# A change to a kernel

A Trainium2 kernel in Tile for eight cores. Each change is traced through the code before it is run; then its result is given, and at the end why.

## The inputs

From the reference program:

~~~python
D_MODEL = 1024
BATCH = 1
SEQ = 512
DEPTH = 2
HEAD_DIM = 64
Q_BLOCK = 128
ROPE_THETA = 10000.0
NORM_EPS = 1e-6
A_HEADS = 4
A_V_DIM = 2 * HEAD_DIM
B_HEADS = 8
B_PATTERNS = ((128, 1), (512, 4), (2048, 16))
C_HEADS = 4
C_NOPE_DIM = 64
C_ROPE_DIM = 32
C_V_DIM = 128
C_Q_RANK = 384
C_KV_RANK = 256
D_HEADS = 4
D_HEAD_DIM = 128
MIX_WIDTH = A_HEADS * A_V_DIM + B_HEADS * HEAD_DIM
EVEN_WIDTHS = (A_HEADS * 2 * HEAD_DIM, A_HEADS * 2 * HEAD_DIM, A_HEADS * A_V_DIM,
               B_HEADS * HEAD_DIM, B_HEADS * HEAD_DIM, B_HEADS * HEAD_DIM)
ODD_WIDTHS = (C_Q_RANK, C_KV_RANK, C_ROPE_DIM,
              D_HEADS * D_HEAD_DIM, D_HEADS * D_HEAD_DIM, D_HEADS * D_HEAD_DIM)
EVEN_IN = 3072
ODD_IN = 2208
D_FF = 2816
CONV_WIDTH = 3
N_EVEN = (DEPTH + 1) // 2
N_ODD = DEPTH // 2
kernel_name = "hybrid_diff_dilated_mla_stickbreak_trunk"
_drawn_inputs = setup_float32
def setup_float32(seed: int = 0) -> dict:
    key = jax.random.key(0)
    ks = iter(jax.random.split(key, 32))
    def dense(shape, fan_in):
        return jax.random.normal(next(ks), shape, jnp.float32) * (fan_in ** -0.5)
    def gain(shape):
        return 1.0 + 0.02 * jax.random.normal(next(ks), shape, jnp.float32)
    def small(shape, std):
        return std * jax.random.normal(next(ks), shape, jnp.float32)
    return {
        "x": jax.random.normal(next(ks), (BATCH, SEQ, D_MODEL), jnp.float32),
        "mix_norm_g": gain((DEPTH, D_MODEL)),
        "ffn_norm_g": gain((DEPTH, D_MODEL)),
        "final_norm_g": gain((D_MODEL,)),
        "ab_w_in": dense((N_EVEN, D_MODEL, EVEN_IN), D_MODEL),
        "a_lambda_q1": small((N_EVEN, HEAD_DIM), 0.1),
        "a_lambda_k1": small((N_EVEN, HEAD_DIM), 0.1),
        "a_lambda_q2": small((N_EVEN, HEAD_DIM), 0.1),
        "a_lambda_k2": small((N_EVEN, HEAD_DIM), 0.1),
        "a_subln_g": gain((N_EVEN, A_V_DIM)),
        "ab_w_out": dense((N_EVEN, MIX_WIDTH, D_MODEL), MIX_WIDTH),
        "cd_w_in": dense((N_ODD, D_MODEL, ODD_IN), D_MODEL),
        "c_q_norm_g": gain((N_ODD, C_Q_RANK)),
        "c_w_uq": dense((N_ODD, C_Q_RANK, C_HEADS * (C_NOPE_DIM + C_ROPE_DIM)), C_Q_RANK),
        "c_kv_norm_g": gain((N_ODD, C_KV_RANK)),
        "c_w_ukv": dense((N_ODD, C_KV_RANK, C_HEADS * (C_NOPE_DIM + C_V_DIM)), C_KV_RANK),
        "cd_w_out": dense((N_ODD, MIX_WIDTH, D_MODEL), MIX_WIDTH),
        "ffn_w_up": dense((DEPTH, D_MODEL, 2 * D_FF), D_MODEL),
        "ffn_conv_w": dense((DEPTH, CONV_WIDTH, D_FF), CONV_WIDTH),
        "ffn_conv_b": small((DEPTH, D_FF), 0.01),
        "ffn_w_down": dense((DEPTH, D_FF, D_MODEL), D_FF),
    }
def setup_float32(seed=0):
    import zlib
    import numpy as np
    out = dict(_drawn_inputs(seed))
    spreads = {}
    factors = {'ffn_norm_g': 2.963,
     'final_norm_g': 2.995,
     'a_lambda_q1': 8.0,
     'a_subln_g': 4.072,
     'c_q_norm_g': 8.0,
     'c_kv_norm_g': 8.0,
     'ffn_conv_b': 8.0}
    for name, (base, spread) in spreads.items():
        noise = np.random.default_rng([zlib.crc32(name.encode()), seed]).standard_normal(out[name].shape)
        drawn = base * np.exp(spread * noise) if base else spread * noise
        out[name] = __import__('jax').numpy.asarray(drawn.astype(out[name].dtype))
    for name, factor in factors.items():
        out[name] = (out[name] * factor).astype(out[name].dtype)
    return out
def setup_inputs():
    return {k: jnp.asarray(v).astype(jnp.bfloat16) for k, v in setup_float32(0).items()}
~~~

## The kernel

This version passes the check below. Parts that the changes do not touch are left out, as marked.

~~~python
import numpy as np
import concourse.bass as bass
from concourse import mybir
ALL = ("core_a", "core_b", "hbm")
F32 = mybir.dt.float32
BF = mybir.dt.bfloat16
FP16 = mybir.dt.float16
AF = mybir.ActivationFunctionType
OP = mybir.AluOpType
AX = mybir.AxisListType
G = [list(range(8))]
NEG = -60000.0
def input_shard_spec():
    return {
        "x": (None, ALL, None),
        "ffn_conv_w": (None, None, ALL),
        "ffn_conv_b": (None, ALL),
        "ffn_w_down": (None, ALL, None),
    }
def _rope(seq, dim):
    inv = 10000.0 ** (-np.arange(0, dim, 2, dtype=np.float32) / dim)
    ang = np.arange(seq, dtype=np.float32)[:, None] * inv[None, :].astype(np.float32)
    return np.cos(ang).T, np.sin(ang).T
def _perm(n, half):
    m = np.zeros((n, n), np.float32)
    for b in range(0, n, 2 * half):
        for i in range(half):
            m[b + half + i, b + i] = -1.0
            m[b + i, b + half + i] = 1.0
    return m
def _tables():
    c, s = _rope(512, 64)
    cos0 = np.tile(c, (4, 1))
    sin0 = np.tile(s, (4, 1))
# ... lines 35 to 37 left out
    def logw(d):
        w = (d >= 0) * ((d <= 128) * 1.0 + (d % 4 == 0) * 1.0 + (d % 16 == 0) * 1.0)
        return np.where(w > 0, np.log(np.maximum(w, 1.0)), NEG)
# ... lines 41 to 60 left out
        mt = [np.where((kb * 128 + i)[:, None] <= q[None, :], 0.0, NEG) for kb in range(2)]
# ... lines 62 to 66 left out
        sl = slice(64 * r, 64 * r + 64)
# ... lines 68 to 72 left out
def kernel(tc, ins, outs):
# ... lines 74 to 85 left out
    st = contextlib.ExitStack()
    with st:
        cp = st.enter_context(tc.sbuf_pool(name="cp", bufs=1))
        wk = st.enter_context(tc.sbuf_pool(name="wk", bufs=4))
        ps = st.enter_context(tc.psum_pool(name="ps", bufs=6))
        pl = st.enter_context(tc.psum_pool(name="pl", bufs=2))
        def sb(shape, dt, name):
            return cp.tile(shape, dt, name=name)
        def psum(shape, dt=F32, name="pst"):
            return ps.tile(shape, dt, name=name, tag="ps")
        def lpsum(shape, dt=F32, name="plt"):
            return pl.tile(shape, dt, name=name, tag="pl")
        def after(inst, on, sync=True):
            if on is not None:
                tc.add_manual_dep(
                    inst.ins,
                    on.ins.name,
                    mybir.DependencyInfo(
                        mybir.DependencyClass.Sync if sync else mybir.DependencyClass.NoSync,
                        mybir.DependencyReason.DATA,
                    ),
                    reason="order",
                )
            return inst
        def load(dst, src, gate=None):
            return after(nc.sync.dma_start(out=dst, in_=src), gate)
        xrow = sb([64, 1024], BF, "xrow")
# ... lines 113 to 115 left out
        identb = tb[:, 0:128]
        perm0 = tb[:, 128:256]
# ... lines 118 to 131 left out
        cos0 = tf[:, 128:640]
        sin0 = tf[:, 640:1152]
        msA = tf[:, 1152:1280]
        mtA = tf[:, 1280:1408]
        msB = tf[:, 1408:1920]
        mtB = tf[:, 1920:2432]
        ntri = tf[:, 2432:2560]
        nones = tf[:, 2560:2688]
        lamv = sb([128, 4, 64], BF, "lamv")
        wo0 = sb([128, 8, 1024], BF, "wo0")
        def load_qkv_rest(gate):
            load(wv0[:, :, 0:128], wab[:, :, bass.ds(head * 128 + 1024, 128)], gate)
            load(wv0[:, :, 128:192], wab[:, :, bass.ds(pid * 64 + 2560, 64)], gate)
            load(tf[:, 0:1152], f16_d[:, 0:1152], gate)
            load(tf[:, 1152:2688], f16_d[:, 1152:2688], gate)
        def small_loads():
            for n_, k_ in enumerate(("a_lambda_q1", "a_lambda_k1", "a_lambda_q2", "a_lambda_k2")):
                yield lamv[:, n_, :], ins[k_][0:1, :].broadcast_to([128, 64])
            yield grow[40:41, :], ins["a_subln_g"][:, :]
            yield grow[16:32, :], ins["ffn_norm_g"].rearrange("l (t p) -> (l t) p", p=128)
            yield grow[32:40, :], ins["final_norm_g"].rearrange("(t p) -> t p", p=128)
            yield grow[41:44, :], ins["c_q_norm_g"].rearrange("l (t p) -> (l t) p", p=128)
            yield grow[44:46, :], ins["c_kv_norm_g"].rearrange("l (t p) -> (l t) p", p=128)
            yield gcv[0:6, :], ins["ffn_conv_w"].rearrange("l j f -> (l j) f")
            yield gcv[6:8, :], ins["ffn_conv_b"][:, :]
        def wo_loads(dst, name):
            src = ins[name][0].rearrange("(t p) n -> p t n", p=128)
            for j in range(4):
                yield dst[:, 2 * j : 2 * j + 2, :], src[:, 2 * j : 2 * j + 2, :]
        ffw = [(sb([128, 8, 704], BF, f"wu{l}"), sb([128, 3, 1024], BF, f"wd{l}")) for l in range(2)]
        def up_loads(l):
            wu = ffw[l][0]
            wup = ins["ffn_w_up"][l].rearrange("(t p) n -> p t n", p=128)
            for c in range(2):
                for j in range(2):
                    yield wu[:, 4 * j : 4 * j + 4, 352 * c : 352 * c + 352], wup[:, 4 * j : 4 * j + 4, bass.ds(pid * 352 + 2816 * c, 352)]
        def down_loads(l):
            wd = ffw[l][1]
            yield wd[:, 0:2, :], ins["ffn_w_down"][l, 0:256].rearrange("(t p) n -> p t n", p=128)
            yield wd[0:96, 2, :], ins["ffn_w_down"][l, 256:352]
        def run_loads(gate, *gens):
            for g in gens:
                for d_, s_ in g:
                    load(d_, s_, gate)
        def mixed(a, b):
            a, b = list(a), list(b)
            for i in range(max(len(a), len(b))):
                yield from a[i : i + 1]
                yield from b[i : i + 1]
        wcd = ins["cd_w_in"][0].rearrange("(t p) n -> p t n", p=128)
        wc = sb([128, 8, 672], BF, "wc")
        wdd = sb([128, 8, 384], BF, "wdd")
        wuq = sb([128, 3, 96], BF, "wuq")
        wkv = sb([128, 2, 192], BF, "wkv")
        th = sb([128, 1280], FP16, "th")
        tck = sb([128, 128], FP16, "tck")
        def wc_loads():
            for j in range(2):
                yield wc[:, 4 * j : 4 * j + 4, :], wcd[:, 4 * j : 4 * j + 4, 0:672]
        def l1_loads():
            for j in range(3):
                yield wdd[:, :, 128 * j : 128 * j + 128], wcd[:, :, bass.ds(head * 128 + (672 + 512 * j), 128)]
            yield tck[:], ck_d[bass.ds(pid, 1), :, :].rearrange("o p f -> (o p) f")
            yield wuq[:], ins["c_w_uq"][0].rearrange("(t p) n -> p t n", p=128)[:, :, bass.ds(head * 96, 96)]
            yield wkv[:], ins["c_w_ukv"][0].rearrange("(t p) n -> p t n", p=128)[:, :, bass.ds(head * 192, 192)]
            yield th[:], hv_d[bass.ds(half, 1), :, :].rearrange("o p f -> (o p) f")
        ones = sb([128, 128], BF, "ones")
        nc.vector.memset(ones[:], 1.0)
        wrm = sb([128, 512], BF, "wrm")
        nc.gpsimd.memset(wrm[:], 1.0)
        eps = sb([128, 1], F32, "eps")
        nc.vector.memset(eps[:], 1e-6)
        one1 = sb([128, 1], F32, "one1")
        nc.vector.memset(one1[:], 1.0)
        nc.scalar.preload_act_table_set("natural_log_exp_and_others")
        st.enter_context(tc.manual_schedule(engines={mybir.EngineType.Activation, mybir.EngineType.PE}))
        hAG = [[sb([128, 4, 8, 64], FP16, f"hAG{i}_{p}") for p in range(2)] for i in range(2)]
        recA = sb([128, 8, 64], FP16, "recA")
        recB = sb([128, 8, 64], FP16, "recB")
        cAG = sb([128, 6, 8, 64], FP16, "cAG")
        recC = sb([128, 8, 32], FP16, "recC")
        recD = sb([128, 8, 32], FP16, "recD")
        recF = [sb([128, 8, 2, 64], FP16, f"recF{p}") for p in range(4)]
        shared = [t for a in hAG for t in a] + [recA, recB, cAG, recC, recD] + recF
        cc = st.enter_context(tc.collective(replica_groups=G, shared_outs=[t[:] for t in shared], sems=23))
        semi = iter(cc.sems)
        def send(dst, src, **kw):
            s = next(semi)
            inc = cc.remote_dma_broadcast_einops(dst[:], src, remote_sem=s, **kw)
            cc.wait_inc(s, inc, acquire=[dst[:]])
        def allgather(dst, src, pat):
            send(dst, src, repeat=pat)
        def alltoall(dst, src, pat):
            send(dst, src, rearrange=pat)
        def mm(o_, l_, r_, start, stop):
            nc.tensor.matmul(o_, l_, r_, start=start, stop=stop, skip_group_check=True)
        def warm(n, rhs=None):
            r_ = wrm[:] if rhs is None else rhs
            w = 1
            for d_ in r_.shape[1:]:
                w *= d_
            pw = psum([128, w], name="pw")
            for _ in range(n):
                mm(pw[:], ones[:], r_, True, True)
        warm(6)
        gt = sb([128, 46], F32, "gt")
        pg = psum([128, 16], BF)
        nc.tensor.transpose(pg[:], grow[0:16, :], identb[0:16, 0:16])
        nc.vector.tensor_copy(gt[:, 0:16], pg[:])
        gcw = sb([128, 3, 8], F32, "gcw")
        gsub = sb([128, 1], F32, "gsub")
        nlam = sb([128, 1], F32, "nlam")
        def convw(l, j, pc):
            return gcw[:, pc, 3 * l + j : 3 * l + j + 1]
        def convb(l, pc):
            return gcw[:, pc, 6 + l : 7 + l]
        def small_params():
            pg = psum([128, 46], BF)
            nc.tensor.transpose(pg[:], grow[:, :], identb[0:46, 0:46])
            nc.vector.tensor_copy(gt[:, 16:46], pg[:, 16:46])
            pcv = psum([128, 3, 8], BF)
            for pc in range(3):
                w = 128 if pc < 2 else 96
                nc.tensor.transpose(pcv[0:w, pc, :], gcv[:, 128 * pc : 128 * pc + w], identb[0:8, 0:8])
            nc.vector.tensor_copy(gcw[:, 0:2, :], pcv[:, 0:2, :])
            nc.vector.tensor_copy(gcw[0:96, 2, :], pcv[0:96, 2, :])
            nc.vector.tensor_scalar(gsub[:], gt[:, 40:41], 0.8, None, OP.mult)
            lp = sb([128, 2, 64], F32, "lp")
            ls = sb([128, 2], F32, "ls")
            lvv = lamv[:].rearrange("p (a b) f -> p a b f", b=2)
            nc.vector.tensor_tensor(lp[:], lvv[:, :, 0, :], lvv[:, :, 1, :], OP.mult)
            nc.vector.tensor_reduce(ls[:], lp[:], AX.X, OP.add)
            le = sb([128, 2], F32, "le")
            nc.scalar.activation(le[:], ls[:], AF.Exp)
            nc.vector.tensor_tensor(nlam[:], le[:, 1:2], le[:, 0:1], OP.subtract)
            nc.vector.tensor_scalar(nlam[:], nlam[:], -0.2, None, OP.add)
        def rstd_of(sq_list, n, width, tag):
            pm = psum([128, width])
            for k, s_ in enumerate(sq_list):
                mm(pm[:], ones[:], s_, k == 0, k == len(sq_list) - 1)
            return rstd_fin(pm, n, width)
        def rstd_fin(pm, n, width):
            ln = wk.tile([128, width], F32, name="ln", tag="s")
            nc.scalar.activation(ln[:], pm[:], AF.Ln, bias=eps[:], scale=1.0 / n)
            rs = wk.tile([128, width], F32, name="rs", tag="s")
            nc.scalar.activation(rs[:], ln[:], AF.Exp, scale=-0.5)
            return rs
        last = [None]
        class Norm:
            def __init__(self, gcol, name, hdt=FP16):
                self.gcol, self.name = gcol, name
                self.sq = wk.tile([128, 8, 64], BF, name="sq", tag="b")
                self.xg = wk.tile([128, 8, 64], F32, name="xg", tag="f")
                self.h = sb([128, 8, 64], hdt, name)
                self.pm = lpsum([128, 64], name="pm") if False else psum([128, 64], name="pm")
                self.first = True
            def part(self, xt, a, b):
                nc.scalar.activation(self.sq[:, a:b, :], xt[:, a:b, :], AF.Square)
                g_ = gt[:, self.gcol + a : self.gcol + b].unsqueeze(2).broadcast_to([128, b - a, 64])
                nc.vector.tensor_tensor(self.xg[:, a:b, :], xt[:, a:b, :], g_, OP.mult)
            def sums(self, a, b):
                for t in range(a, b):
                    mm(self.pm[:], ones[:], self.sq[:, t, :], self.first, t == 7)
                    self.first = False
            def finish(self, i=None):
                rs = rstd_fin(self.pm, 1024, 64)
                for p in range(2):
                    sl = slice(4 * p, 4 * p + 4)
                    last[0] = nc.vector.tensor_tensor(self.h[:, sl, :], self.xg[:, sl, :], rs[:].unsqueeze(1).broadcast_to([128, 4, 64]), OP.mult)
                    if i is not None:
                        allgather(hAG[i % 2][p], self.h[:, sl, :], "R p t c -> S p t R c")
                return self.h
        def gathered(i):
            return lambda kt: hAG[i % 2][kt // 4][:, kt % 4, :, :].rearrange("p r c -> p (r c)")
        xT = sb([128, 8, 64], F32, "xT0")
        n0 = Norm(0, "h0")
        for p in range(2):
            px = psum([128, 4, 64], BF)
            for t in range(4):
                tt = 4 * p + t
                nc.tensor.transpose(px[:, t, :], xrow[:, 128 * tt : 128 * tt + 128], identb[0:64, 0:64])
            nc.vector.tensor_copy(xT[:, 4 * p : 4 * p + 4, :], px[:])
        warm(3)
        for p in range(2):
            n0.part(xT, 4 * p, 4 * p + 4)
            n0.sums(4 * p, 4 * p + 4)
        h0 = n0.finish(0)
        h0f = h0[:].rearrange("p t c -> p (t c)")
        warm(4)
        warm(8, h0f)
        load_qkv_rest(last[0])
        def ffn(l, xt, nrm, i, pre1, nxt):
            wu, wd = ffw[l]
            h = nrm.finish(i)
            hk = gathered(i)
            nc.scalar.preload_act_table_set("silu_and_others")
            warm(3)
            warm(6, h[:].rearrange("p t c -> p (t c)"))
            ws = [128, 128, 96]
            pgs = [psum([128, 512], name="pgt") for _ in range(3)]
            for p in range(2):
                for pc in range(3):
# ... lines 334 to 336 left out
            for pc in range(3):
                w = ws[pc]
                pgt = pgs[pc]
                t2 = wk.tile([128, 512], F32, name="t2", tag="f")
                g_ = nc.scalar.activation(t2[0:w, :], pgt[0:w, :], AF.Identity, bias=convb(l, pc)[0:w], scale=convw(l, 2, pc)[0:w])
                if pc == 0:
                    pre1(g_)
                nc.vector.scalar_tensor_tensor(t2[0:w, 1:512], pgt[0:w, 0:511], convw(l, 1, pc)[0:w], t2[0:w, 1:512], OP.mult, OP.add)
                nc.vector.scalar_tensor_tensor(t2[0:w, 2:512], pgt[0:w, 0:510], convw(l, 0, pc)[0:w], t2[0:w, 2:512], OP.mult, OP.add)
                sil.append(t2)
            acts = []
            for pc in range(3):
                w = ws[pc]
                s_ = sb([128, 512], FP16, f"sl{pc}")
                nc.scalar.activation(s_[0:w, :], sil[pc][0:w, :], AF.Silu)
                pvt = lpsum([128, 512], name="pvt")
                for kt in range(8):
                    mm(pvt[0:w, :], wu[:, kt, 352 + 128 * pc : 352 + 128 * pc + w], hk(kt), kt == 0, kt == 7)
                a_ = sb([128, 512], FP16, f"ac{pc}")
                nc.vector.tensor_tensor(a_[0:w, :], s_[0:w, :], pvt[0:w, :], OP.mult)
                acts.append(a_)
            xn = sb([128, 8, 64], F32, f"xf{l}")
# ... lines 359 to 378 left out
            for q in range(4):
                sl = slice(2 * q, 2 * q + 2)
                pr = psum([128, 2, 64], name="pr")
                for r in range(8):
                    mm(pr[:], identb, recF[q][:, r, :, :], r == 0, r == 7)
                nc.vector.tensor_tensor(xn[:, sl, :], xt[:, sl, :], pr[:], OP.add)
                nxt.part(xn, 2 * q, 2 * q + 2)
                if q:
                    nxt.sums(2 * q - 2, 2 * q)
            nxt.sums(6, 8)
            return xn
        def wout(xt, first, second, nxt, perm):
            xn = sb([128, 8, 64], F32, nxt.name + "x")
            pys = [lpsum([128, 4, 64], name="py") for _ in range(2)]
            for n_, terms in enumerate((first, second)):
                for p in range(2):
                    for t in range(4):
                        for k, (w_, r_) in enumerate(terms):
                            mm(pys[p][:, t, :], w_[:, 512 * p + 128 * t : 512 * p + 128 * t + 128], r_, n_ == 0 and t == 0 and k == 0, n_ == 1 and k == len(terms) - 1)
                    if n_ == 1:
                        sl = slice(4 * p, 4 * p + 4)
                        if perm:
                            nc.vector.tensor_tensor(
                                xn[:, sl, :].rearrange("p t (c h) -> p t h c", h=2),
                                xt[:, sl, :].rearrange("p t (c h) -> p t h c", h=2),
                                pys[p][:].rearrange("p t (h c) -> p t h c", h=2),
                                OP.add,
                            )
                        else:
                            nc.vector.tensor_tensor(xn[:, sl, :], xt[:, sl, :], pys[p][:], OP.add)
                        nxt.part(xn, 4 * p, 4 * p + 4)
            nxt.sums(0, 8)
            return xn
        hk = gathered(0)
        pq = lpsum([128, 512])
        pk = lpsum([128, 512])
        for p in range(2):
            for kt in range(4 * p, 4 * p + 4):
                mm(pq[:], wq0[:, kt, :], hk(kt), kt == 0, kt == 7)
            for kt in range(4 * p, 4 * p + 4):
                mm(pk[:], wk0[:, kt, :], hk(kt), kt == 0, kt == 7)
        def rope_a(pin, sc, np_, w):
            raw = wk.tile([128, w], FP16, name="raw", tag="b")
            last[0] = nc.scalar.activation(raw[0:np_, :], pin, AF.Copy, scale=sc)
            return raw
        def rope_b(raw, cos, sin, perm, np_, w, name):
            prt = psum([128, w])
            mm(prt[0:np_, :], perm, raw[0:np_, :], True, True)
            res = sb([128, w], FP16, name)
            nc.vector.tensor_tensor(res[0:np_, :], raw[0:np_, :], cos, OP.mult)
            u = wk.tile([128, w], FP16, name="u", tag="b")
            nc.vector.tensor_tensor(u[0:np_, :], prt[0:np_, :], sin, OP.mult)
            nc.vector.tensor_tensor(res[0:np_, :], res[0:np_, :], u[0:np_, :], OP.add)
            return res
        vall = sb([128, 4, 256], FP16, "vall")
        def vproj(s_):
            pv = psum([128, 192])
            for kt in range(8):
                mm(pv[:], hk(kt)[:, 128 * s_ : 128 * s_ + 128], wv0[:, kt, :], kt == 0, kt == 7)
            nc.scalar.copy(vall[:, s_, 0:192], pv[:])
            nc.vector.tensor_copy(vall[:, s_, 192:256], pv[:, 128:192])
        qraw = rope_a(pq[:], 0.125, 128, 512)
        run_loads(last[0], mixed(list(wo_loads(wo0, "ab_w_out")) + list(up_loads(0)), small_loads()))
        kraw = rope_a(pk[:], 1.0, 128, 512)
        vproj(0)
        qT = rope_b(qraw, cos0, sin0, perm0, 128, 512, "qT0")
        vproj(1)
        kT = rope_b(kraw, cos0, sin0, perm0, 128, 512, "kT0")
        vproj(2)
        vproj(3)
        def soft_finish(po, pden, w, name):
            ln = wk.tile([128, w], F32, name="lnd", tag="f")
            nc.scalar.activation(ln[:], pden, AF.Ln)
            rd = wk.tile([128, w], F32, name="rd", tag="f")
            nc.scalar.activation(rd[:], ln[:], AF.Exp, scale=-1.0)
            o_ = sb([128, w], FP16, name)
            last[0] = nc.vector.tensor_tensor(o_[:], po, rd[:], OP.mult)
            return o_
        class Att:
            def __init__(self, r0, ms, mt, voff, name, isA):
                self.rows, self.ms, self.mt, self.voff, self.name, self.isA = slice(r0, r0 + 64), ms, mt, voff, name, isA
                self.dg = sb([128, 512], BF, "dg" + name)
                self.ets = []
            def S(self, qb):
                n = (qb + 1) * 128
                S = psum([128, 512])
                mm(S[:, 0:n], qT[self.rows, qb * 128 : qb * 128 + 128], kT[self.rows, 0:n], True, False)
                if self.isA:
                    mm(S[:, n - 128 : n], identh, self.ms, False, True)
                else:
                    mm(S[:, 0:n], identh, self.ms[:, 512 - n : 512], False, True)
                nm = wk.tile([128, 1], F32, name="nm")
                nc.vector.tensor_reduce(nm[:], S[:, 0:n], AX.X, OP.max, negate=True)
                nc.vector.tensor_scalar(self.dg[:, qb * 128 : qb * 128 + 128], identb, nm[:], None, OP.mult)
            def T(self, kb):
                n = (4 - kb) * 128
                T = psum([128, 512])
                mm(T[:, 0:n], kT[self.rows, kb * 128 : kb * 128 + 128], qT[self.rows, kb * 128 : 512], True, False)
                if self.isA:
                    mm(T[:, 0:128], identh, self.mt, False, False)
                else:
                    mm(T[:, 0:n], identh, self.mt[:, 0:n], False, False)
                mm(T[:, 0:n], ones[:], self.dg[:, kb * 128 : 512], False, True)
                e = sb([128, n], FP16, f"e{self.name}{kb}")
                nc.scalar.activation(e[:], T[:, 0:n], AF.Exp)
                self.ets.append((kb, e))
            def PV(self, mk):
                self.po = mk([128, 512])
                self.pden = mk([128, 512])
                for n_, (kb, e) in enumerate(self.ets):
                    mm(self.po[:, kb * 128 : 512], vall[:, kb, self.voff : self.voff + 128], e[:], n_ == 0, n_ == 3)
                    mm(self.pden[:, kb * 128 : 512], ones[:], e[:], n_ == 0, n_ == 3)
            def fin(self):
                return soft_finish(self.po[:], self.pden[:], 512, "o" + self.name)
        A = Att(0, msA, mtA, 0, "A", True)
        B = Att(64, msB, mtB, 128, "B", False)
        for qb in range(4):
            A.S(qb)
        for qb in range(4):
            B.S(qb)
        for kb in range(4):
            A.T(kb)
        for kb in range(2):
            B.T(kb)
        A.PV(lpsum)
        oA = A.fin()
        alltoall(recA, oA[:], "R p (S c) -> S p R c")
        for kb in range(2, 4):
            B.T(kb)
        B.PV(psum)
        small_params()
        oB = B.fin()
        alltoall(recB, oB[:], "R p (S c) -> S p R c")
        d = sb([128, 4, 64], F32, "dcomb")
        rav = recA[:].rearrange("p (h c) f -> p h c f", c=2)
        g_ = nc.vector.scalar_tensor_tensor(d[:], rav[:, :, 1, :], nlam[:], rav[:, :, 0, :], OP.mult, OP.add)
        sqd = sb([128, 256], BF, "sqd")
        nc.scalar.activation(sqd[:], d[:].rearrange("p h f -> p (h f)"), AF.Square)
        warm(4)
        rs = rstd_of([sqd[:]], 128, 256, "d")
        oa = sb([128, 4, 64], FP16, "oa")
        nc.vector.scalar_tensor_tensor(oa[:].rearrange("p h f -> p (h f)"), d[:].rearrange("p h f -> p (h f)"), gsub[:], rs[:], OP.mult, OP.mult)
        ob = sb([128, 4, 64], FP16, "ob")
        rbv = recB[:].rearrange("p (h c) f -> p h c f", c=2)
        g_ = nc.vector.tensor_copy(ob[0:64], rbv[0:64, :, 0, :])
        nc.scalar.copy(ob[64:128], rbv[64:128, :, 1, :])
        run_loads(g_, down_loads(0), wc_loads())
        warm(4, oB[:])
        n1 = Norm(16, "hf0")
        x1 = wout(
            xT,
            [(wo0[:, k, :], oa[:, k, :]) for k in range(4)],
            [(wo0[:, 4 + k, :], ob[:, k, :]) for k in range(4)],
            n1,
            False,
        )
        wo1 = sb([128, 8, 1024], BF, "wo0")
        n2 = Norm(8, "h2")
        x2 = ffn(0, x1, n1, 1, lambda g_: run_loads(g_, l1_loads(), up_loads(1), down_loads(1)), n2)
        h2 = n2.finish(2)
        hk = gathered(2)
        ct = sb([128, 6, 64], FP16, "ct")
        nc.gpsimd.memset(ct[:, 5, :], 0.0)
        pc_ = psum([128, 5, 64])
        pk5 = psum([128, 64])
        for m in range(5):
            for kt in range(8):
                mm(pc_[:, m, :], wc[:, kt, 128 * m : 128 * m + 128], h2[:, kt, :], kt == 0, kt == 7)
        for kt in range(8):
            mm(pk5[64:96, :], wc[:, kt, 640:672], h2[:, kt, :], kt == 0, kt == 7)
        csq = sb([128, 5, 64], BF, "csq")
        nc.scalar.activation(csq[:], pc_[:], AF.Square)
        krr = sb([96, 64], FP16, "krr")
        nc.gpsimd.memset(krr[:], 0.0)
        nc.scalar.copy(krr[64:96, :], pk5[64:96, :])
        rq = rstd_of([csq[:, m, :] for m in range(3)], 384, 64, "cq")
        rk = rstd_of([csq[:, m, :] for m in range(3, 5)], 256, 64, "ck")
        for m in range(5):
            nc.vector.scalar_tensor_tensor(ct[:, m, :], pc_[:, m, :], gt[:, 41 + m : 42 + m], (rq if m < 3 else rk)[:], OP.mult, OP.mult)
        pkp = psum([128, 64])
        mm(pkp[0:96, :], perm1, krr[:], True, True)
        kt1 = sb([128, 64], F32, "kt1")
        kt2 = sb([128, 64], F32, "kt2")
        nc.vector.tensor_tensor(kt1[64:96, :], krr[64:96, :], tck[64:96, 0:64], OP.mult)
        nc.vector.tensor_tensor(kt2[64:96, :], pkp[64:96, :], tck[64:96, 64:128], OP.mult)
        nc.vector.tensor_tensor(ct[64:96, 5, :], kt1[64:96, :], kt2[64:96, :], OP.add)
        allgather(cAG, ct[:], "R p t c -> S p t R c")
        pdq = psum([128, 512])
        pdk = psum([128, 512])
# ... lines 568 to 576 left out
        vD = sb([128, 4, 128], FP16, "vD")
        def vdproj(s_):
            pv = psum([128, 128])
            for kt in range(8):
                mm(pv[:], hk(kt)[:, 128 * s_ : 128 * s_ + 128], wdd[:, kt, 256:384], kt == 0, kt == 7)
            (nc.scalar.copy if s_ % 2 else nc.vector.tensor_copy)(vD[:, s_, :], pv[:])
# ... lines 583 to 590 left out
        for kb in (2, 3, 0, 1):
# ... lines 592 to 594 left out
        for j in (1, 0):
            w = 256 if j == 0 else 128
            zc = wk.tile([128, 2, w], F32, name="zc", tag="f")
# ... lines 598 to 618 left out
        for s_ in range(4):
# ... lines 620 to 622 left out
        def zcum(kb):
            zt = zz[kb // 2][:, kb % 2, :]
            mm(zt, ntri, sp[kb // 2][:, kb % 2, :], False, True)
            for k2 in range(kb + 1, 4):
                s2 = sp[k2 // 2][:, k2 % 2, :]
                if kb // 2 == k2 // 2:
                    mm(zt, nones, s2, False, True)
                else:
                    mm(zt[:, 128:256], nones, s2, False, True)
        for kb in (3, 2, 1, 0):
            zcum(kb)
        dgC = sb([128, 256], BF, "dgC")
        for t in range(2):
            n = 256 * (t + 1)
            S = psum([128, 512])
            mm(S[:, 0:n], qC[0:96, 128 * t : 128 * t + 128], kCf[0:96, 0:n], True, False)
            mm(S[:, n - 256 : n], identh, mr1, False, True)
            nm = wk.tile([128, 1], F32, name="nm")
            nc.vector.tensor_reduce(nm[:], S[:, 0:n], AX.X, OP.max, negate=True)
            nc.vector.tensor_scalar(dgC[:, 128 * t : 128 * t + 128], identb, nm[:], None, OP.mult)
        for j in (1, 0):
            nc.scalar.activation(aT[j][:], zz[j][:], AF.Exp)
        poD = psum([128, 256])
        for n_, kb in enumerate((0, 1, 2, 3)):
            mm(poD[:, 0:256] if kb < 2 else poD[:, 128:256], vD[:, kb, :], aT[kb // 2][:, kb % 2, :], n_ == 0, n_ == 3)
        oD = sb([128, 256], FP16, "oD")
        nc.scalar.copy(oD[:], poD[:])
        alltoall(recD, oD[:], "R p (S c) -> S p R c")
        TT = [psum([128, 2, 256]), psum([128, 2, 128])]
        eC = [sb([128, 2, 256], FP16, "eC0"), sb([128, 2, 128], FP16, "eC1")]
        for kb in range(4):
            tt = TT[kb // 2][:, kb % 2, :]
            qs = slice(0, 256) if kb < 2 else slice(128, 256)
            mm(tt, kCf[0:96, kb * 128 : kb * 128 + 128], qC[0:96, qs], True, False)
            mm(tt[:, 0:128], identh, mt1[kb % 2], False, False)
            mm(tt, ones[:], dgC[:, qs], False, True)
        for j in range(2):
            nc.scalar.activation(eC[j][:], TT[j][:], AF.Exp)
        poC = psum([128, 256])
        pdC = psum([128, 256])
        for kb in range(4):
            qs = slice(0, 256) if kb < 2 else slice(128, 256)
            mm(poC[:, qs], vC[:, kb, :], eC[kb // 2][:, kb % 2, :], kb == 0, kb == 3)
            mm(pdC[:, qs], ones[:], eC[kb // 2][:, kb % 2, :], kb == 0, kb == 3)
        oC = soft_finish(poC[:], pdC[:], 256, "oC")
        alltoall(recC, oC[:], "R p (S c) -> S p R c")
        n3 = Norm(24, "hf1")
        x3 = wout(
            x2,
            [(wo1[:, 4 + k, :], recD[:, 2 * k : 2 * k + 2, :]) for k in range(4)],
            [(wo1[:, k, :], recC[:, 2 * k : 2 * k + 2, :]) for k in range(4)],
            n3,
            True,
        )
        n4 = Norm(32, "yT", BF)
        x4 = ffn(1, x3, n3, 3, lambda g_: None, n4)
        yT = n4.finish()
        pf = psum([128, 4, 128], BF)
        for t in range(8):
            p0 = 64 * (t // 4)
            nc.tensor.transpose(pf[p0 : p0 + 64, t % 4, :], yT[:, t, :], identb)
        yr = sb([128, 512], BF, "yr")
        nc.vector.tensor_copy(yr[:], pf[:].rearrange("p t c -> p (t c)"))
        ov = out[0].rearrange("(r s) (h g f) -> g h s r f", s=64, h=2, g=2)
        for g in range(2):
            ya = hAG[0][g]
            yv = ya[:].rearrange("p t r c -> p (t r c)").bitcast(BF).rearrange("p (r f) -> p r f", r=8)
            s_ = next(semi)
            inc = cc.remote_dma_broadcast_einops(yv, yr[:, 256 * g : 256 * g + 256], remote_sem=s_, repeat="R p f -> S p R f")
            cc.wait_inc(s_, inc, acquire=[ya[:]])
            nc.sync.dma_start(out=ov[g, 0], in_=yv[0:64])
            nc.scalar.dma_start(out=ov[g, 1], in_=yv[64:128])
~~~

## The check

Each version is built for the chip and then run in the instruction-level simulator with its race detector on. The run must end, and the outputs must be finite and agree with the reference within bounds. A version can fail by a data race, a semaphore race, a deadlock, NaN or inf, wrong values, a read of memory that it has not written, or a refusal by the build. The simulator fills memory that was never written with NaN and refuses most reads of bytes that still belong to an earlier tile. Tile gives a tile its slot at its first write; tiles of one tag take their slots in the order in which the code first writes them, while other ready work may be reordered; a deadlock over slots is found when the kernel is built. The race detector takes semaphore waits and drains, with what follows from them, as order. Queue order serves between TensorE's matmuls and transposes, except in the row-tile case below; on another engine it does not order a compute instruction's write after an earlier compute instruction's read, whatever the distance. It also counts as data races, when nothing orders them, two engines on one PSUM bank and 32-partition quadrant, reads included; two matmuls from different row tiles of one tiling mode into one bank and quadrant; and two Pool instructions in which different Q7 cores both read or both write the same 16 partitions, the cores being counted from each operand's start partition. A wait on an engine's compute instruction covers its earlier compute instructions. Most reads of SBUF or PSUM bytes last written under another tensor's name are refused, padding included.

## Change 1, to the kernel above

~~~diff
--- before.py
+++ after.py
@@ -173,11 +173,11 @@
             for g in gens:
                 for d_, s_ in g:
                     load(d_, s_, gate)
-        def mixed(a, b):
-            a, b = list(a), list(b)
-            for i in range(max(len(a), len(b))):
-                yield from a[i : i + 1]
-                yield from b[i : i + 1]
+        def spread(a, b):
+            b = list(b)
+            for n_, i in enumerate(a):
+                yield i
+                yield from b[3 * n_ : 3 * n_ + 3]
         wcd = ins["cd_w_in"][0].rearrange("(t p) n -> p t n", p=128)
         wc = sb([128, 8, 672], BF, "wc")
         wdd = sb([128, 8, 384], BF, "wdd")
@@ -186,8 +186,8 @@
         th = sb([128, 1280], FP16, "th")
         tck = sb([128, 128], FP16, "tck")
         def wc_loads():
-            for j in range(2):
-                yield wc[:, 4 * j : 4 * j + 4, :], wcd[:, 4 * j : 4 * j + 4, 0:672]
+            for j in range(4):
+                yield wc[:, 2 * j : 2 * j + 2, :], wcd[:, 2 * j : 2 * j + 2, 0:672]
         def l1_loads():
             for j in range(3):
                 yield wdd[:, :, 128 * j : 128 * j + 128], wcd[:, :, bass.ds(head * 128 + (672 + 512 * j), 128)]
@@ -198,7 +198,13 @@
         ones = sb([128, 128], BF, "ones")
         nc.vector.memset(ones[:], 1.0)
         wrm = sb([128, 512], BF, "wrm")
-        nc.gpsimd.memset(wrm[:], 1.0)
+        nc.vector.memset(wrm[:], 1.0)
+        qA = sb([128, 512], FP16, "qA")
+        qB = sb([128, 512], FP16, "qB")
+        vall = sb([128, 4, 256], FP16, "vall")
+        nc.gpsimd.memset(qA[64:128, :], 0.0)
+        nc.gpsimd.memset(qB[0:64, :], 0.0)
+        nc.gpsimd.memset(vall[:, :, 192:256], 1.0)
         eps = sb([128, 1], F32, "eps")
         nc.vector.memset(eps[:], 1e-6)
         one1 = sb([128, 1], F32, "one1")
@@ -207,13 +213,14 @@
         st.enter_context(tc.manual_schedule(engines={mybir.EngineType.Activation, mybir.EngineType.PE}))
         hAG = [[sb([128, 4, 8, 64], FP16, f"hAG{i}_{p}") for p in range(2)] for i in range(2)]
         recA = sb([128, 8, 64], FP16, "recA")
-        recB = sb([128, 8, 64], FP16, "recB")
+        recB = sb([64, 8, 64], FP16, "recB")
         cAG = sb([128, 6, 8, 64], FP16, "cAG")
         recC = sb([128, 8, 32], FP16, "recC")
         recD = sb([128, 8, 32], FP16, "recD")
         recF = [sb([128, 8, 2, 64], FP16, f"recF{p}") for p in range(4)]
-        shared = [t for a in hAG for t in a] + [recA, recB, cAG, recC, recD] + recF
-        cc = st.enter_context(tc.collective(replica_groups=G, shared_outs=[t[:] for t in shared], sems=23))
+        recR = sb([128, 8, 1], F32, "recR")
+        shared = [recR] + [t for a in hAG for t in a] + [recA, recB, cAG, recC, recD] + recF
+        cc = st.enter_context(tc.collective(replica_groups=G, shared_outs=[t[:] for t in shared], sems=26))
         semi = iter(cc.sems)
         def send(dst, src, **kw):
             s = next(semi)
@@ -311,14 +318,14 @@
                 tt = 4 * p + t
                 nc.tensor.transpose(px[:, t, :], xrow[:, 128 * tt : 128 * tt + 128], identb[0:64, 0:64])
             nc.vector.tensor_copy(xT[:, 4 * p : 4 * p + 4, :], px[:])
-        warm(3)
+        warm(4)
         for p in range(2):
             n0.part(xT, 4 * p, 4 * p + 4)
             n0.sums(4 * p, 4 * p + 4)
         h0 = n0.finish(0)
         h0f = h0[:].rearrange("p t c -> p (t c)")
         warm(4)
-        warm(8, h0f)
+        warm(6, h0f)
         load_qkv_rest(last[0])
         def ffn(l, xt, nrm, i, pre1, nxt):
             wu, wd = ffw[l]
@@ -421,48 +428,51 @@
             raw = wk.tile([128, w], FP16, name="raw", tag="b")
             last[0] = nc.scalar.activation(raw[0:np_, :], pin, AF.Copy, scale=sc)
             return raw
-        def rope_b(raw, cos, sin, perm, np_, w, name):
+        def rope_b(raw, cos, sin, perm, np_, w, name, split=None):
             prt = psum([128, w])
             mm(prt[0:np_, :], perm, raw[0:np_, :], True, True)
             res = sb([128, w], FP16, name)
             nc.vector.tensor_tensor(res[0:np_, :], raw[0:np_, :], cos, OP.mult)
             u = wk.tile([128, w], FP16, name="u", tag="b")
             nc.vector.tensor_tensor(u[0:np_, :], prt[0:np_, :], sin, OP.mult)
+            if split:
+                for n_, t_ in enumerate(split):
+                    sl = slice(64 * n_, 64 * n_ + 64)
+                    nc.vector.tensor_tensor(t_[sl, :], res[sl, :], u[sl, :], OP.add)
+                return None
             nc.vector.tensor_tensor(res[0:np_, :], res[0:np_, :], u[0:np_, :], OP.add)
             return res
-        vall = sb([128, 4, 256], FP16, "vall")
         def vproj(s_):
             pv = psum([128, 192])
             for kt in range(8):
                 mm(pv[:], hk(kt)[:, 128 * s_ : 128 * s_ + 128], wv0[:, kt, :], kt == 0, kt == 7)
             nc.scalar.copy(vall[:, s_, 0:192], pv[:])
-            nc.vector.tensor_copy(vall[:, s_, 192:256], pv[:, 128:192])
         qraw = rope_a(pq[:], 0.125, 128, 512)
-        run_loads(last[0], mixed(list(wo_loads(wo0, "ab_w_out")) + list(up_loads(0)), small_loads()))
+        run_loads(last[0], spread(wo_loads(wo0, "ab_w_out"), small_loads()), up_loads(0))
         kraw = rope_a(pk[:], 1.0, 128, 512)
         vproj(0)
-        qT = rope_b(qraw, cos0, sin0, perm0, 128, 512, "qT0")
+        rope_b(qraw, cos0, sin0, perm0, 128, 512, "qtmp", split=(qA, qB))
         vproj(1)
         kT = rope_b(kraw, cos0, sin0, perm0, 128, 512, "kT0")
         vproj(2)
         vproj(3)
-        def soft_finish(po, pden, w, name):
-            ln = wk.tile([128, w], F32, name="lnd", tag="f")
+        def soft_finish(po, pden, w, name, np_=128):
+            ln = wk.tile([np_, w], F32, name="lnd", tag="f")
             nc.scalar.activation(ln[:], pden, AF.Ln)
-            rd = wk.tile([128, w], F32, name="rd", tag="f")
+            rd = wk.tile([np_, w], F32, name="rd", tag="f")
             nc.scalar.activation(rd[:], ln[:], AF.Exp, scale=-1.0)
-            o_ = sb([128, w], FP16, name)
+            o_ = sb([np_, w], FP16, name)
             last[0] = nc.vector.tensor_tensor(o_[:], po, rd[:], OP.mult)
             return o_
         class Att:
-            def __init__(self, r0, ms, mt, voff, name, isA):
-                self.rows, self.ms, self.mt, self.voff, self.name, self.isA = slice(r0, r0 + 64), ms, mt, voff, name, isA
+            def __init__(self, q, ms, mt, voff, name, isA):
+                self.q, self.ms, self.mt, self.voff, self.name, self.isA = q, ms, mt, voff, name, isA
                 self.dg = sb([128, 512], BF, "dg" + name)
                 self.ets = []
             def S(self, qb):
                 n = (qb + 1) * 128
                 S = psum([128, 512])
-                mm(S[:, 0:n], qT[self.rows, qb * 128 : qb * 128 + 128], kT[self.rows, 0:n], True, False)
+                mm(S[:, 0:n], self.q[:, qb * 128 : qb * 128 + 128], kT[:, 0:n], True, False)
                 if self.isA:
                     mm(S[:, n - 128 : n], identh, self.ms, False, True)
                 else:
@@ -473,7 +483,7 @@
             def T(self, kb):
                 n = (4 - kb) * 128
                 T = psum([128, 512])
-                mm(T[:, 0:n], kT[self.rows, kb * 128 : kb * 128 + 128], qT[self.rows, kb * 128 : 512], True, False)
+                mm(T[:, 0:n], kT[:, kb * 128 : kb * 128 + 128], self.q[:, kb * 128 : 512], True, False)
                 if self.isA:
                     mm(T[:, 0:128], identh, self.mt, False, False)
                 else:
@@ -484,34 +494,40 @@
                 self.ets.append((kb, e))
             def PV(self, mk):
                 self.po = mk([128, 512])
-                self.pden = mk([128, 512])
+                if self.isA:
+                    self.pden = mk([128, 512])
                 for n_, (kb, e) in enumerate(self.ets):
                     mm(self.po[:, kb * 128 : 512], vall[:, kb, self.voff : self.voff + 128], e[:], n_ == 0, n_ == 3)
-                    mm(self.pden[:, kb * 128 : 512], ones[:], e[:], n_ == 0, n_ == 3)
+                    if self.isA:
+                        mm(self.pden[:, kb * 128 : 512], ones[:], e[:], n_ == 0, n_ == 3)
             def fin(self):
-                return soft_finish(self.po[:], self.pden[:], 512, "o" + self.name)
-        A = Att(0, msA, mtA, 0, "A", True)
-        B = Att(64, msB, mtB, 128, "B", False)
-        for qb in range(4):
+                if self.isA:
+                    return soft_finish(self.po[:], self.pden[:], 512, "o" + self.name)
+                return soft_finish(self.po[0:64, :], self.po[64:128, :], 512, "o" + self.name, 64)
+        A = Att(qA, msA, mtA, 0, "A", True)
+        B = Att(qB, msB, mtB, 128, "B", False)
+        for qb in (3, 2, 1, 0):
             A.S(qb)
-        for qb in range(4):
+        for qb in (3, 2, 1, 0):
             B.S(qb)
-        for kb in range(4):
+        for kb in (3, 2, 1, 0):
             A.T(kb)
-        for kb in range(2):
+        for kb in (3, 2):
             B.T(kb)
+        small_params()
         A.PV(lpsum)
         oA = A.fin()
         alltoall(recA, oA[:], "R p (S c) -> S p R c")
-        for kb in range(2, 4):
+        run_loads(last[0], down_loads(0))
+        for kb in (1, 0):
             B.T(kb)
-        B.PV(psum)
-        small_params()
+        B.PV(lpsum)
         oB = B.fin()
         alltoall(recB, oB[:], "R p (S c) -> S p R c")
+        run_loads(last[0], wc_loads())
         d = sb([128, 4, 64], F32, "dcomb")
         rav = recA[:].rearrange("p (h c) f -> p h c f", c=2)
-        g_ = nc.vector.scalar_tensor_tensor(d[:], rav[:, :, 1, :], nlam[:], rav[:, :, 0, :], OP.mult, OP.add)
+        nc.vector.scalar_tensor_tensor(d[:], rav[:, :, 1, :], nlam[:], rav[:, :, 0, :], OP.mult, OP.add)
         sqd = sb([128, 256], BF, "sqd")
         nc.scalar.activation(sqd[:], d[:].rearrange("p h f -> p (h f)"), AF.Square)
         warm(4)
@@ -520,10 +536,8 @@
         nc.vector.scalar_tensor_tensor(oa[:].rearrange("p h f -> p (h f)"), d[:].rearrange("p h f -> p (h f)"), gsub[:], rs[:], OP.mult, OP.mult)
         ob = sb([128, 4, 64], FP16, "ob")
         rbv = recB[:].rearrange("p (h c) f -> p h c f", c=2)
-        g_ = nc.vector.tensor_copy(ob[0:64], rbv[0:64, :, 0, :])
-        nc.scalar.copy(ob[64:128], rbv[64:128, :, 1, :])
-        run_loads(g_, down_loads(0), wc_loads())
-        warm(4, oB[:])
+        nc.vector.tensor_copy(ob[0:64], rbv[:, :, 0, :])
+        nc.scalar.copy(ob[64:128], rbv[:, :, 1, :])
         n1 = Norm(16, "hf0")
         x1 = wout(
             xT,
@@ -674,21 +688,42 @@
             n3,
             True,
         )
-        n4 = Norm(32, "yT", BF)
+        yas = [hAG[0][j][:].rearrange("p t r c -> p (t r c)").bitcast(BF).rearrange("p (r f) -> p r f", r=8) for j in range(2)]
+        class FinalNorm:
+            name = "fin"
+            def __init__(self):
+                self.sq = wk.tile([128, 8, 64], BF, name="sq", tag="b")
+                self.pm = psum([128, 1], name="pmf")
+                self.first = True
+            def part(self, xt, a, b):
+                q = a // 2
+                hs = slice(64 * (q // 2), 64 * (q // 2) + 64)
+                xg = wk.tile([128, 2, 64], BF, name="xgf", tag="xgf")
+                g_ = gt[:, 32 + a : 32 + b].unsqueeze(2).broadcast_to([128, b - a, 64])
+                nc.vector.tensor_tensor(xg[:], xt[:, a:b, :], g_, OP.mult)
+                nc.scalar.activation(self.sq[:, a:b, :], xt[:, a:b, :], AF.Square)
+                pf = psum([128, 2, 128], BF, name="pf")
+                for t in range(2):
+                    nc.tensor.transpose(pf[hs, t, :], xg[:, t, :], identb)
+                yr = sb([128, 256], BF, f"yr{q}")
+                nc.vector.tensor_copy(yr[hs, :], pf[hs].rearrange("p t c -> p (t c)"))
+                j = q % 2
+                s_ = next(semi)
+                inc = cc.remote_dma_broadcast_einops(yas[j][hs], yr[hs, :], remote_sem=s_, repeat="R p f -> S p R f")
+                cc.wait_inc(s_, inc, acquire=[yas[j][hs]])
+            def sums(self, a, b):
+                for t in range(a, b):
+                    for h_ in range(2):
+                        mm(self.pm[64 * h_ : 64 * h_ + 64, :], self.sq[:, t, :], ones[:, 0:1], t == 0, t == 7)
+        n4 = FinalNorm()
         x4 = ffn(1, x3, n3, 3, lambda g_: None, n4)
-        yT = n4.finish()
-        pf = psum([128, 4, 128], BF)
-        for t in range(8):
-            p0 = 64 * (t // 4)
-            nc.tensor.transpose(pf[p0 : p0 + 64, t % 4, :], yT[:, t, :], identb)
-        yr = sb([128, 512], BF, "yr")
-        nc.vector.tensor_copy(yr[:], pf[:].rearrange("p t c -> p (t c)"))
-        ov = out[0].rearrange("(r s) (h g f) -> g h s r f", s=64, h=2, g=2)
-        for g in range(2):
-            ya = hAG[0][g]
-            yv = ya[:].rearrange("p t r c -> p (t r c)").bitcast(BF).rearrange("p (r f) -> p r f", r=8)
-            s_ = next(semi)
-            inc = cc.remote_dma_broadcast_einops(yv, yr[:, 256 * g : 256 * g + 256], remote_sem=s_, repeat="R p f -> S p R f")
-            cc.wait_inc(s_, inc, acquire=[ya[:]])
-            nc.sync.dma_start(out=ov[g, 0], in_=yv[0:64])
-            nc.scalar.dma_start(out=ov[g, 1], in_=yv[64:128])
+        rr = rstd_fin(n4.pm, 1024, 1)
+        send(recR, rr[:], repeat="R p f -> S p R f")
+        ov = out[0].rearrange("(r s) (h j f) -> j h s r f", s=64, h=2, j=2)
+        for j in range(2):
+            yo = yas[j]
+            for g in range(2):
+                for r in range(4 * g, 4 * g + 4):
+                    nc.vector.tensor_scalar(yo[:, r, :], yo[:, r, :], recR[:, r, :], None, OP.mult)
+                nc.sync.dma_start(out=ov[j, 0][:, 4 * g : 4 * g + 4], in_=yo[0:64, 4 * g : 4 * g + 4, :])
+                nc.scalar.dma_start(out=ov[j, 1][:, 4 * g : 4 * g + 4], in_=yo[64:128, 4 * g : 4 * g + 4, :])
~~~

### Trace

1. The diff, hunk by hunk.
 - `mixed` becomes `spread`; `wc_loads` goes from 2 to 4 pieces.
 - `wrm` memset moves from Pool to VectorE. New `qA`, `qB`; `vall` is moved up. Three Pool memsets are added.
 - `recB` shrinks to 64 rows, `recR` is added, and sems go from 23 to 26.
 - Warm counts change.
 - `rope_b` gains `split`. `vproj` loses its VectorE copy.
 - `soft_finish` gains `np_`. `Att` takes whole-height q tiles, its loops are reversed, and B drops `pden`.
 - `small_params` and some loads move. `ob` copies read 64 rows, and `warm(4, oB[:])` goes.
 - `FinalNorm` replaces the last `Norm`, with four early sends, `recR` and an in-place scaling.

2. Does `spread` lose a load? `wo_loads` yields 4 items and `small_loads` yields 4+5+2 = 11. The slices are b[0:3], b[3:6], b[6:9], b[9:12], so all 11 come out. `wc_loads` covers tiles 0-1, 2-3, 4-5, 6-7. Both close.

3. Who writes `qA` and `qB` before `A.S`? `t_[sl, :] = res[sl, :] + u[sl, :]` writes qA rows 0-63 and qB rows 64-127. The Pool memsets write qA rows 64-127 and qB rows 0-63. Every byte has a writer under its own name, and the foreign half of `kT` meets zeros. Both VectorE SBUF inputs start at the same partition, 0 or 64.

4. The three Pool memsets need their cores traced:
 `nc.gpsimd.memset(qA[64:128, :], 0.0)`
 `nc.gpsimd.memset(qB[0:64, :], 0.0)`
 `nc.gpsimd.memset(vall[:, :, 192:256], 1.0)`
 Under the check, cores are counted from the operand's start. The first gives core 0 partitions 64-79, core 1 80-95, core 2 96-111, core 3 112-127. The second gives cores 0-3 partitions 0-63. The third starts at 0, so core 4 has 64-79 and core 7 has 112-127.
 First against second: disjoint partitions. Second against third: partitions 0-63 lie with the same cores. First against third: partitions 64-79 are written by core 0 and then by core 4, and likewise for the other three groups.

5. Does anything order the first memset before the third? The tiles differ, so they share no bytes from which a dependency would arise. Neither instruction reads anything, and no `after` names them. The memset between is on Pool too and adds no wait. Program order does not serve: the Trainium skill's page "GPSIMD Engine Reference" says that consecutive Pool instructions are no barrier between Q7 cores, and that a core starts the next instruction as soon as its own share is done. The bytes differ, but the check's rule names the 16 partitions, and it counts reads against reads, so it does not ask for shared bytes. The earlier version's printed Pool memsets (`wrm`, `ct`, `krr`) all start at partition 0, so each partition group kept one core. This suspicion stays open as a data race.

6. Do the reversed `T` loops break the accumulation in `PV`? `ets` is now (3, 2, 1, 0). The first matmul writes columns 384:512 with start and clears the bank's bits. kb=2 writes 256:512: 256:384 finds clear bits and overwrites, 384:512 adds. kb=0 ends with all 512 columns. The skill's PSUM page states exactly that element-wise rule. `po` and `pden` sit in separate banks, so neither start harms the other.

7. B's denominator: `vall[:, kb, 128:256]` holds v in 128:192 and ones in 192:256, so `po` rows 0-63 are the sums and rows 64-127 the denominators. `vproj` writes 0:192 and the memset 192:256. `soft_finish` reads PSUM rows 64-127 into `ln` rows 0-63, then multiplies one PSUM input by one SBUF input. `oB` is [64, 512], which matches `recB` [64, 8, 64]; `ob` fills both halves from 64 rows. Values close.

8. Could `B.PV(lpsum)` deadlock on two `pl` slots? A uses both. ScalarE runs A's Ln and Exp before the exps of B.T(1) and B.T(0), VectorE then writes `oA`, and the slots free. B.PV comes after on TensorE, and nothing in A.fin waits for it. `small_params` earlier needs loaded `grow`, `gcv`, `lamv` and `identb`, and two `ps` slots that VectorE drains.

9. Semaphores: four norms take 8, recA-recD 4, cAG 1, two FFNs 4 each by the four `recF` tiles (their sends are in left-out lines), the final sends 4, `recR` 1. That is 8+4+1+8+4+1 = 26, equal to `sems=26`.

10. `FinalNorm` by hand. q=0: `hs` 0:64, j=0; q=1: 0:64, j=1; q=2: 64:128, j=0; q=3: 64:128, j=1. Feature 256q+f equals 512h+256j+f, as `(h j f)` wants. Each `yr{q}` row read by the send was copied from `pf[hs]`, fully written by two transposes. `pm` takes M=64, N=1 matmuls at column halves 0 and 64, started at t=0 and stopped at t=7; both halves hold the same 64 token sums, so `rr` fits rows p and p+64 alike.

11. May a peer write `hAG[0]` early? Layer 1's reads of `hk` precede the FFN's TensorE work. A peer's q=0 part needs `recF[0]` from all cores, so those reads are over. `wait_inc` acquires each half of `yas[j]` before the scaling, and `recR` is acquired by `send`. Each output DMA reads only rows already scaled, and the other g touches other r. The extra bf16 rounding in `xg` is small.

12. Slots and space: `pf` and `pr` alternate on six `ps` slots with VectorE freeing each; `xgf` is a new tag of 256-byte tiles. The growth is a few KiB, and some tables and tile bodies are left out, so no total is formed.

13. Weighing. The attention rewrite, the slots, the semaphore count and the final scaling all close. What remains is step 4: `qA[64:128]` and `vall[0:128]`, two unordered Pool writes in which cores 0-3 and cores 4-7 serve the same partitions 64-127. It depends on no data value and arises at the start of the kernel. The doubt is whether the builder itself adds a wait between them; no printed line does. The forecast is a data race reported on these Pool memsets.

Verdict before the run: it fails with a data race (chance of passing: 36 in 100).

### Result

The version passed the check.

## Why change 1 passed

A near version was refused by the build:

~~~text
ValueError: Not enough space for pool "wk" with 17.125 kb per partition, max_allocated=0 in MemoryType.SB. There was 17.09375 kb per partition left
Pool allocated at kernel.py:89
~~~

From that version to this one:

~~~diff
--- before.py
+++ after.py
@@ -722,8 +722,8 @@
         ov = out[0].rearrange("(r s) (h j f) -> j h s r f", s=64, h=2, j=2)
         for j in range(2):
-            yo = sb([128, 8, 256], BF, f"yo{j}")
+            yo = yas[j]
             for g in range(2):
                 for r in range(4 * g, 4 * g + 4):
-                    nc.vector.tensor_scalar(yo[:, r, :], yas[j][:, r, :], recR[:, r, :], None, OP.mult)
+                    nc.vector.tensor_scalar(yo[:, r, :], yo[:, r, :], recR[:, r, :], None, OP.mult)
                 nc.sync.dma_start(out=ov[j, 0][:, 4 * g : 4 * g + 4], in_=yo[0:64, 4 * g : 4 * g + 4, :])
                 nc.scalar.dma_start(out=ov[j, 1][:, 4 * g : 4 * g + 4], in_=yo[64:128, 4 * g : 4 * g + 4, :])
~~~

The tight place is SBUF space, and the tiles that decide it are those of the final scaling. The near version's message gives 17.125 KiB wanted by pool "wk" and 17.09375 KiB left, which is 0.03125 KiB, or 32 bytes, short. Its differing line is `yo = sb([128, 8, 256], BF, f"yo{j}")`: 8 × 256 × 2 = 4096 bytes per partition, twice, so 8192 bytes. With `yo = yas[j]` the scaled rows stay in the gather buffers, nothing is added, and "wk" fits. The rule is the builder's, from the message: a pool must fit in what the others leave.

Scaling in place must then be safe. In this last stage only the four `FinalNorm` sends push into these buffers; the pushes of `n0` and `n2` into `hAG[0]` were acquired earlier. `cc.wait_inc(s_, inc, acquire=[yas[j][hs]])` makes this core's later reads and writes of each half wait for its count. `send(recR, ...)` does the same for `recR`. Source and destination of `tensor_scalar` are the same bytes, row by row, and each output DMA reads only rows scaled before it.

The three Pool memsets do put different cores on partitions 64-127, but `qA` and `vall` share no bytes. Why no race was reported on them is not shown: the check's rule as printed names partitions and not bytes, and no printed line orders the first memset before the third.

On a chip. No chip run of this version is shown, and a pass in the simulator leaves that open.

The trace in hindsight. The race forecast in steps 5 and 13 came out false. Step 5 took `nc.gpsimd.memset(qA[64:128, :], 0.0)` and `nc.gpsimd.memset(vall[:, :, 192:256], 1.0)` as a race although it had noted that the bytes differ. It followed the "same 16 partitions" wording as printed, and the pass does not show what spared the pair. The GPSIMD page it cited describes stale bytes read by another core; neither memset reads. The core counting in step 4 is right. Whether the build placed a wait between the memsets was not shown by any run.

Step 12's "a few KiB" is right, but it was not counted. From the printed shapes, `qA` and `qB` add 2048 bytes, the four `yr{q}` 2048, `recR` 32, and tag `xgf` 4 × 256 = 1024, while `yT` and the old `yr` release 2048. The total could not be formed, but the step never noted that reusing `yas[j]` spares 8192 bytes. Step 11 did cover the in-place scaling and its acquires.

To carry over. When a Pool write with a shifted start partition is added, trace which cores serve its partitions and those of its Pool neighbours, and keep a forecast of a race open while the waits that the build places are not shown. When a result is scaled in place in a gather buffer, check that every push into it is acquired first, and count the space a separate tile would have taken.
